# A change to a kernel

A Trainium2 kernel in raw Bass. Each change is traced through the code before it is run; then its result is given, and at the end why.

## The inputs

From the reference program:

~~~python
D_MODEL = 2048
BATCH = 1
SEQ = 256
DEPTH = 2
HEAD_DIM = 64
DIFF_HEADS = 8
DIFF_QK = 2 * DIFF_HEADS * HEAD_DIM
DIFF_V_DIM = 2 * HEAD_DIM
DIFF_V = DIFF_HEADS * DIFF_V_DIM
Q_BLOCK = 128
SWA_Q_HEADS = 16
SWA_KV_HEADS = 2
SWA_GROUP = SWA_Q_HEADS // SWA_KV_HEADS
SWA_WINDOW = 128
SWA_BLOCK = 128
SWA_Q = SWA_Q_HEADS * HEAD_DIM
SWA_KV = SWA_KV_HEADS * HEAD_DIM
EVEN_SPLITS = [DIFF_QK, DIFF_QK, DIFF_V, SWA_Q, SWA_KV, SWA_KV]
EVEN_IN = sum(EVEN_SPLITS)
MIX_WIDTH = DIFF_V + SWA_Q
LRU_WIDTH = D_MODEL
LRU_BLOCKS = 8
LRU_BLOCK_DIM = LRU_WIDTH // LRU_BLOCKS
CONV_WIDTH = 4
LRU_C = 8.0
D_FF = 4 * D_MODEL
N_EVEN = (DEPTH + 1) // 2
N_ODD = DEPTH // 2
EPS = 1e-6
DEPTH_2 = 1
ATTN_WIDTH = D_MODEL // 2
SSM_WIDTH = D_MODEL - ATTN_WIDTH
HEAD_DIM_2 = 128
N_HEADS = ATTN_WIDTH // HEAD_DIM_2
ROT_DIM = HEAD_DIM_2 // 4
ROPE_THETA = 500000.0
DILATED_PATTERNS = ((128, 1), (512, 4), (2048, 16))
ATT_BLOCK = 128
SSM_GROUP = 16
SSM_STATE = 64
DT_MIN = 1e-3
def setup_inputs(seed=0):
    out = dict(first_inputs(seed))
    for name, value in second_inputs(seed + 1).items():
        if name != "x":
            out[name + "_2"] = value
    return out
def setup_inputs(seed=0):
    import zlib
    import numpy as np
    out = dict(_drawn_inputs(seed))
    spreads = {}
    factors = {'even_sinks': 3.428,
     'odd_gate_b': 8.0,
     'norm1_g_2': 8.0,
     'a_re_2': 64.0,
     'a_im_2': 57.04,
     'log_dt_2': 64.0,
     'b_re_2': 64.0,
     'b_im_2': 64.0,
     'c_re_2': 64.0,
     'c_im_2': 64.0,
     'b_glu_2': 28.19,
     'norm2_g_2': 7.657,
     'final_g_2': 7.766}
    for name, (base, spread) in spreads.items():
        noise = np.random.default_rng([zlib.crc32(name.encode()), seed]).standard_normal(out[name].shape)
        drawn = base * np.exp(spread * noise) if base else spread * noise
        out[name] = __import__('jax').numpy.asarray(drawn.astype(out[name].dtype))
    for name, factor in factors.items():
        out[name] = (out[name] * factor).astype(out[name].dtype)
    return out
~~~

## The kernel

This version passes the check below. Parts that the changes do not touch are left out, as marked.

~~~python
from collections import namedtuple
from contextlib import ExitStack, contextmanager
import math
import numpy as np
import concourse.bass as bass
# ... lines 6 to 11 stand in the diff
P = 128
SEQ = 256
M = SEQ // P
D = 2048
KT = D // P
CH = 512
# ... lines 18 to 32 left out
C_ARE, C_AIM, C_LDT = 256, 288, 320
# ... lines 34 to 37 left out
SEMAPHORES = {
    "x_loaded0": "the first quarter of x's columns is in SBUF",
# ... lines 40 to 42 left out
    "loaded": "the identity and the first norm's gain are in SBUF (16 a DMA)",
    "rows_loaded": "the parameters that are turned are in SBUF (16 a DMA)",
    "params_loaded": "the other parameters are in SBUF (16 a DMA)",
    "masks_loaded": "the dilated attention's mask and counts are in SBUF",
# ... lines 47 to 53 left out
    "zeros_ready": "ht_h's first two tiles are zero",
    "rows_ready": "dt's rows stand beside the other parameters' rows",
    "eps_ready": "eps_col and guard are written",
    "params_turned": "the parameters are turned in PSUM",
    "col_ready": "the turned parameters, and exp(log dt), are in SBUF",
    "hi_ready": "scalar: the hi part of a unit is written",
    "lo_ready": "vector: the lo part of a unit is written, its slot of the ring is free",
    "unit_used": "tensor: the products with a unit are done, its hi and lo slots are free",
    "half_used": "tensor: the products of a chunk's first token tile are done",
    "half_free_act": "scalar has read a chunk's first token tile out of PSUM",
    "half_free_dve": "vector has read a chunk's first token tile out of PSUM",
    "psum_free_act": "scalar has read a chunk out of its PSUM pair",
    "psum_free_dve": "vector has read a chunk out of its PSUM pair",
    "staged": "vector: a chunk is staged for its turn (squared, gelu or rotary applied)",
# ... lines 68 to 73 stand in the diff
    "tot_ready": "vector: the tokens' sums of squares are added up",
    "root_ready": "scalar: root of the mean square + eps",
    "rs_ready": "vector: its reciprocal, the stage's rms factors",
    "gain_loaded0": "an even chunk of a gain is on all partitions (16 a chunk)",
    "gain_loaded1": "the same for an odd chunk",
    "gain_used": "vector: it is multiplied in",
    "x_ready": "vector: a chunk of the residual stream (of a token tile, in a lead with a norm) is up to date",
    "end_added": "vector: the first half of the last chunk's second token tile is added to x",
    "out_ready_dve": "vector: a chunk of the last two of a token tile is normed",
    "out_ready_act": "scalar: a chunk of the first two",
# ... lines 84 to 88 left out
    "a_qk_hi": "scalar: the hi parts of a pair of heads' q, and of its k in two blocks of a diagonal",
    "a_qk_lo": "vector: their lo parts",
    "a_scores": "tensor: scores of an item of the first layer's attention",
    "a_biased": "vector: scaled, masked, and their maximum is taken; their banks are free",
    "a_exp": "scalar: exp and its sums",
    "a_probs": "vector: the difference of a pair's probabilities, or 1 / sum with the sink",
    "a_scaled": "scalar: a window item's probabilities times 1 / sum",
    "a_turned": "tensor: the probabilities are turned in PSUM",
    "a_copied": "vector: and copied to SBUF",
    "a_mixed": "tensor: the product with v is in PSUM",
    "a_out": "scalar: and in SBUF",
    "o_root": "scalar: roots of the mean squares of some heads",
    "o_normed": "vector: these heads' outputs are normed",
    "o_turned": "tensor: and turned in PSUM",
    "o_hi": "scalar: their hi part",
    "o_lo": "vector: their lo part",
    "w_hi": "scalar: the hi part of two tiles of the window attention",
# ... lines 106 to 110 left out
    "gated": "gpsimd: input gate times xc of a part",
    "gate_free": "scalar: a gate of a part is out of PSUM",
# ... lines 113 to 116 left out
    "lru_driven": "vector: sqrt(1 - a^2) times the gated input of a part",
    "lru_scanned": "vector: the scan of a part",
    "lru_z": "vector: the scan times the y branch",
    "b_raw_loaded": "S5's B is in SBUF",
    "s5_dt": "scalar: exp(log dt)",
    "s5_asked": "gpsimd: the arguments of S5's exp and sin, and |lambda|^2",
    "s5_given": "scalar: their exp and sin",
    "s5_recip": "vector: 1 / |lambda|^2",
    "c_loaded": "a group's C is in SBUF (64 a group)",
    "b_padded": "gpsimd: a group's B and a B at their places among zeros",
    "b_turned": "tensor: these and C are turned in PSUM",
    "b_copied": "scalar: the turned B and a B are in SBUF",
    "c_copied": "scalar: the turned C is in SBUF",
    "c_scaled": "gpsimd: and C a",
    "k0_ready": "tensor: C B of a group is in PSUM",
    "k0_copied": "scalar: and in SBUF",
# ... lines 133 to 135 left out
    "rot_stored": "a group's rotations are",
    "b_zeroed": "gpsimd: b_w and decays are zero",
    "decayed": "scalar: a group's decays are in decays, zero at each state's first place",
    "b_loaded": "a group's B is back in SBUF (128 a group)",
    "cw_loaded": "a group's C is (16 a group)",
    "rot_loaded0": "an even group's rotations are (16 a group)",
    "rot_loaded1": "an odd group's rotations are (16 a group)",
# ... lines 143 to 145 left out
    "bu_summed": "vector: and its two parts are added up",
    "scanned": "vector: a group's scans",
    "rot_used": "vector: they are turned forth, the rotations are read",
# ... lines 149 to 155 left out
    "y_hi": "scalar: the hi part of two tiles of it",
    "y_lo": "vector: the lo part",
    "gate_ready": "scalar: the tanh of the glu's gate, of two tiles",
    "z_ready": "vector: four times the gate times gelu(y)",
    "z_hi": "scalar: the hi part of two tiles of that",
    "z_lo": "vector: the lo part",
    "d_scores": "tensor: scores of an item of the dilated attention",
    "d_biased": "vector: scaled, masked, and their maximum; the bank is free",
    "d_exp": "scalar: exp",
    "d_probs": "vector: times the counts, summed, 1 / sum",
    "d_scaled": "scalar: times 1 / sum",
# ... lines 167 to 177 left out
TILES = ((0, 0), (1, 0), (0, 1), (1, 1), (2, 0), (2, 1), (3, 0), (3, 1))
# ... lines 179 to 183 left out
    def add(self, name, k=1):
        self.n[name] = self.n.get(name, 0) + k
        return self.at(name)
    def any(self, name, back=0):
        return self.n.get(name, 0) > back
    def at(self, name, back=0):
        value = self.n.get(name, 0) - back
        return value if self.turn is None or not self.stride.get(name) else self.turn * self.stride[name] + value
    @contextmanager
    def loop(self, turn, trips, **stride):
        before = dict(self.n)
# ... lines 195 to 201 left out
def build(nc, i, out):
# ... lines 203 to 213 left out
    with ExitStack() as ctx:
        base = 18688
        K = 1024
        def at(name, offset, shape, dt=F32):
            return nc.alloc_sbuf_tensor_at(name, [P] + shape, dt, offset=base + int(offset * K))
# ... lines 219 to 224 left out
        xres, acc = at("xres", 128, [M, D]), at("acc", 144, [M, D])
        stg, tmp = at("stg", 160, [M, CH]), at("tmp", 164, [M, CH])
# ... lines 227 to 238 left out
        v_swa, k_swa = at("v_swa", 189, [M, P]), at("k_swa", 190, [2, SEQ])
        prow = at("prow", 190, [3, P])
        o_diff, junk = at("o_diff", 192, [M, 1024]), at("junk", 200, [P])
        qk0, v0 = at("qk0", 96, [24, SEQ]), at("v0", 120, [M, 1024])
# ... lines 243 to 247 left out
        qk2, v2, u2 = at("qk2", 96, [16, SEQ]), at("v2", 112, [M, 1024]), at("u2", 120, [8, SEQ])
# ... lines 249 to 258 left out
        h_re, t_1, t_2, g_re = (s5_v[:, j].rearrange("p (j n) -> p j n", j=4) for j in range(4))
        g_im, h_im = at("g_im", 187.5, [4, HALF])[:], at("h_im", 189.5, [4, HALF])[:]
        decays = at("decays", 200, [4, HALF])
        b_w, c_w = at("b_w", 177, [4, 2, P]), at("c_w", 185, [5, P])
# ... lines 263 to 268 stand in the diff
        turn_ps = ctx.enter_context(nc.psum_tensor("turn_ps", [P, 4, SEQ], F32))
        misc_ps = ctx.enter_context(nc.psum_tensor("misc_ps", [P, 2, CH], F32))
        scratch_b = nc.dram_tensor("scratch_b", (8, P, 4 * P), F32).ap()
        scratch_c = nc.dram_tensor("scratch_c", (8, P, 5 * P), F32).ap()
        scratch_r = nc.dram_tensor("scratch_r", (8, P, 8 * HALF), F32).ap()
        sems = {name: ctx.enter_context(nc.semaphore(name)) for name in SEMAPHORES}
# ... lines 275 to 283 left out
        ITEMS = [(pr, m) for pr in range(4) for m in range(M)]
# ... lines 285 to 292 left out
        def pairs(ap):
            return ap.rearrange("p k (two n) -> p k n two", two=2)
        def natural(ap):
            return ap.rearrange("p k (n two) -> p k n two", two=2)
# ... lines 297 to 300 left out
        HEADS = ([("window", pr, m) for pr in range(8) for m in range(M)]
                 + [("diff", pr, m) for pr in range(8) for m in range(M)])
# ... lines 303 to 325 left out
        def roots(a, e):
            return stat[:, SUB:SUB + 16].rearrange("p (m h) -> p m h", m=M)[:, :, a:e]
        class Program:
            BANKS = ((turn_ps[:].rearrange("p (a two) s -> p a (two s)", two=2), pair[0][:]), (pair[1][:], misc_ps[:]))
            TURNED = ("copy", "relu2", "gelu", "rope", "up", "kv")
            BY = {"kv": "psum_free_act", "copy": "psum_free_act", "relu2": "psum_free_act", "gelu": "psum_free_act",
                  "rope": "psum_free_act", "tokens": "psum_free_act", "silu": "psum_free_act",
                  "sum": "psum_free_dve", "first": "psum_free_dve", "up": "psum_free_dve", "add": "psum_free_dve", "set": "psum_free_dve", "into": "psum_free_dve"}
            STAGED = {"kv": "psum_free_act", "copy": "psum_free_act", "up": "psum_free_dve",
# ... lines 335 to 340 left out
                    with self.T.loop(turn, trips, **stride):
                        yield turn
            def nothing(self, *_, **__):
                pass
# ... lines 345 to 350 stand in the diff
                return 4 if prev.kind == "rope" or prev.kind == "gelu" == kind else min(3, units - 2)
            def lead_psum(self, k):
                if k % 3 == 0:
# ... lines 354 to 361 left out
            HALF = {"psum_free_act": "half_free_act", "psum_free_dve": "half_free_dve"}
# ... lines 363 to 365 left out
        class Sync(Program):
# ... lines 367 to 375 left out
            def params(self, step):
                if step == 0:
                    for dst, src in (
# ... lines 379 to 390 left out
                    ):
                        self.eng.dma_start(dst, src).then_inc(sems["rows_loaded"], 16)
                    return
                for dst, src in (
# ... lines 395 to 403 left out
                ):
                    self.eng.dma_start(dst, src).then_inc(sems["params_loaded"], 16)
            def unit(self, src, width=CH):
# ... lines 407 to 410 left out
                self.eng.dma_start(dst, src).then_inc(sems[f"raw{u % RAW_SLOTS}"], 16)
                self.T.add("unit")
            def chunk(self, kind, w, units=8, width=CH, lead=None, slot=None, prep=None, order=None, **_):
                src, t0, col0 = w
                if lead and lead.kind == "post":
                    self.T.add("x_ready", len(TILES))
                cols = slice(col0, col0 + width) if isinstance(col0, int) else bass.ds(col0, width)
                for j in range(units):
# ... lines 419 to 423 left out
                    tiles = slice(t0 + k, t0 + k + each) if isinstance(t0, int) else bass.ds(t0 + k, each)
                    self.unit(src[:, tiles, cols], width)
# ... lines 426 to 506 left out
            def final(self):
# ... lines 508 to 514 left out
                self.eng.wait_ge(sems["stored"], 16 * 4 * M)
        class Scalar(Program):
            unsquared = None
            def setup(self):
# ... lines 519 to 524 left out
                nc.scalar.activation(col[:, 0:32], misc_ps[:, 0, 0:32], ACT.Copy).then_inc(sems["col_ready"], 1)
# ... lines 526 to 537 left out
            def conv(self):
# ... lines 539 to 545 left out
                nc.scalar.activation(hi[:, r], raw[:, slot], ACT.Copy).then_inc(sems["hi_ready"], 1)
                T.add("unit")
            def evac(self, kind, ps, m, dst=None, width=CH):
                T, by = self.T, self.BY[kind]
# ... lines 550 to 553 left out
                if by == "psum_free_act":
# ... lines 555 to 572 left out
                    a.then_inc(sems[by if m else self.HALF[by]], 1)
                if m == 0:
                    return
                if kind == "gelu":
                    self.eng.wait_ge(sems[by], T.at(by))
                    nc.scalar.activation(tmp[:], stg[:], ACT.Square).then_inc(sems["gelu_a"], 1)
# ... lines 579 to 587 left out
            def square_sums(self, n):
                self.eng.wait_ge(sems["psum_free_dve"], self.T.at("psum_free_dve"))
                self.eng.wait_ge(sems["squared"], self.T.at("squared"))
                for m in range(M):
                    a = nc.scalar.activation(stg[:, m], acc[:, m, n * CH:(n + 1) * CH], ACT.Square,
# ... lines 593 to 595 left out
            def split(self, to):
# ... lines 597 to 600 left out
                    self.eng.wait_ge(sems["split_done"], T.at("split_done"))
# ... lines 602 to 606 left out
                elif to[0] == "lru":
                    pass
                elif to[0] in ("plain", "halves"):
                    self.eng.wait_ge(sems["turned"], T.at("turned"))
                    if to[0] == "plain":
                        a = nc.scalar.activation(to[1], turn_ps[:], ACT.Copy)
                    else:
                        a = nc.scalar.activation(to[1].rearrange("p k (two n) -> p k two n", two=2),
                                                 turn_ps[:].rearrange("p k (n two) -> p k two n", two=2), ACT.Copy)
                    a.then_inc(sems["split_done"], 1)
                    if to[0] == "halves" and not self.paired:
                        self.eng.wait_ge(sems["split_done"], T.at("split_done", -1))
                        self.pair_up(0)
                elif to[0] is not None:
                    self.eng.wait_ge(sems["turned"], T.at("turned"))
                    nc.scalar.activation(to[0], turn_ps[:], ACT.Copy).then_inc(sems["split_hi"], 1)
                    T.add("split_hi")
# ... lines 624 to 632 left out
            def split_conv(self, to):
                T, done = self.T, "conv_done" if to[0] == "conv" else "lru_z"
                self.eng.wait_ge(sems[done], T.add(done))
                nc.scalar.activation(ht_h[:, to[1]:to[1] + 4], conv_o[:], ACT.Copy, scale=1.0 if to[0] == "conv" else 0.5
                                     ).then_inc(sems["split_hi"], 1)
                T.add("split_hi")
            def chunk(self, kind, w, units=8, width=CH, prev=None, lead=None, to=None, dst=None, n=0, ss=True,
                      more=False, final=False, gate=None, lru=None, constant=False, slot=None, slot1=None, prep=None, bank=0,
                      stage=None, tail=False, parts=(), xlead=None, order=None, **_):
                T, ps = self.T, pair[bank]
                T.add("pe", units)
# ... lines 644 to 650 left out
                else:
                    at = self.turn_slot(prev, units, kind)
                    for j in range(units - AHEAD + 1 if tail else units):
                        if j == units - 1 and kind != "flip":
# ... lines 655 to 674 left out
                        if j == (0 if units == 4 else 1) and self.unsquared is not None:
# ... lines 676 to 679 left out
                        if j == (4 if units == 8 else 1) and stage is not None and n < NCH - 1:
                            for k in ((0, 1) if n == 0 else (n + 1,)):
                                name, l = STAGES[stage]
                                self.load_gain(4 * stage + k, i[name][l, k * CH:(k + 1) * CH])
# ... lines 684 to 690 stand in the diff
                        if j == 3 and prev and prev.kind == "flip":
                            self.flip_hi(prev)
                        if prev and (prev.to[0], j) in (("conv", at + 3), ("lru", at + 2)):
                            self.split_conv(prev.to)
# ... lines 695 to 698 left out
                        if j in (1, 2) and gate is not None:
                            self.gate(gate, j - 1)
# ... lines 701 to 712 left out
                    return
                if final:
                    return
                if kind in self.TURNED:
# ... lines 717 to 722 stand in the diff
                self.eng.wait_ge(sems["split_done"], T.at("split_done"))
                for half, banks in enumerate(self.BANKS[prev.width % 2]):
                    a = nc.scalar.activation(halves[:, half], banks[:, :, SEQ:2 * SEQ], ACT.Copy)
                a.then_inc(sems["flip_read"], 1)
            def flip_hi(self, prev):
                T = self.T
                self.eng.wait_ge(sems["staged"], T.add("staged"))
                nc.scalar.activation(prev.to[0], stg[:].rearrange("p m (f s) -> p (m f) s", s=SEQ), ACT.Copy
                                     ).then_inc(sems["split_hi"], 1)
                T.add("split_hi")
                T.add("split_done")
            def load_gain(self, q, src):
# ... lines 735 to 738 left out
                nc.scalar.dma_start(gains[q % 2], src.partition_broadcast(P)).then_inc(sems[f"gain_loaded{q % 2}"], 16)
# ... lines 740 to 783 left out
            def out_square(self, m):
                T, free = self.T, ("half_free_dve", "psum_free_dve")[m]
                self.eng.wait_ge(sems[free], T.at(free))
                self.eng.wait_ge(sems["squared"], T.at("squared"))
                nc.scalar.activation(stg[:, m], acc[:, m, 3 * CH:4 * CH], ACT.Square, accum_out=st(SS + 4 * m + 3)
                                     ).then_inc(sems["squared"], 1)
                T.add("squared")
            def x_square(self, half, m):
                T, w = self.T, 2 * CH
                self.eng.wait_ge(sems["x_ready"], T.n["x_base"] + TILES.index((2 * half + 1, m)) + 1)
                self.eng.wait_ge(sems["squared"], T.at("squared"))
                nc.scalar.activation(stg[:].rearrange("p m n -> p (m n)"), xres[:, m, half * w:(half + 1) * w], ACT.Square,
                                     accum_out=st(SSX + 4 * m + half)).then_inc(sems["squared"], 1)
                T.add("squared")
            def part_square(self, p):
                self.eng.wait_ge(sems["psum_free_dve"], self.T.at("psum_free_dve"))
                self.eng.wait_ge(sems["squared"], self.T.at("squared"))
                for m in range(M):
                    a = nc.scalar.activation(stg[:, m], xres[:, m, p * CH:(p + 1) * CH], ACT.Square,
# ... lines 803 to 805 left out
            def late_hi(self, lead, p, plain=False):
                T, src = self.T, self.late_psum(p, plain)
                for h in range(2):
                    self.eng.wait_ge(sems["turned"], T.add("turned"))
                    for k in range(2):
                        t = 4 * p + 2 * h + k
                        c = lead.gain_col + t
                        a = nc.scalar.activation(lead.x_hi[:, t], src[h][:, k], ACT.Copy, scale=col[:, c:c + 1])
                    a.then_inc(sems["split_hi"], 1)
                    T.add("split_hi")
# ... lines 816 to 821 left out
            def tile_hi(self, lead, p, m):
                T, src, tok = self.T, self.lead_psum(TILES.index((p, m))), slice(m * P, (m + 1) * P)
                for h in range(2):
# ... lines 825 to 829 left out
                    a.then_inc(sems["split_hi"], 1)
# ... lines 831 to 837 left out
            def first_hi(self, lead, n):
                T, src = self.T, self.part_psum(n)
                self.eng.wait_ge(sems["turned"], T.add("turned"))
                for k in range(4):
# ... lines 842 to 844 left out
                    if k % 2:
                        a.then_inc(sems["split_hi"], 1)
# ... lines 847 to 871 left out
            def gate(self, c, g):
# ... lines 873 to 927 left out
                    self.eng.wait_ge(sems["split_done"], self.T.at("split_done"))
# ... lines 929 to 984 left out
            def prepare(self, g, j):
                if j == 3 and g < 8:
# ... lines 987 to 992 left out
                    for ri in range(2):
                        turned = pair[1][:, 1, ri * P:(ri + 1) * P].rearrange("p (j h q) -> p j h q", h=2, q=16)
                        to = c_out[:, ri].rearrange("p (j h q) -> p j h q", h=2, q=16)
                        for h in range(2):
                            half = slice(64 * h, 64 * h + 64)
# ... lines 998 to 1017 left out
                    self.eng.wait_ge(sems["split_done"], self.T.at("split_done"))
# ... lines 1019 to 1065 left out
            def y_hi(self, n):
                tiles = slice(2 * Y_ORDER[n], 2 * Y_ORDER[n] + 2)
                self.eng.wait_ge(sems["y_gelu"], (1, 1, 2, 3)[n])
                nc.scalar.activation(natural(yt_h[:, tiles]), pairs(u2[:, tiles]), ACT.Copy).then_inc(sems["y_hi"], 1)
# ... lines 1070 to 1079 left out
            def glu_gate(self, half):
                self.eng.wait_ge(sems["unit_used"], self.glu_base + 4 * half + 4)
# ... lines 1082 to 1112 left out
            def final(self):
                T = self.T
                for m in range(M):
# ... lines 1116 to 1130 left out
                    for n in range(2):
                        y = acc[:, m, n * CH:(n + 1) * CH]
                        nc.scalar.activation(y, y, ACT.Copy, scale=st(RS + m)).then_inc(sems["out_ready_act"], 1)
                self.eng.wait_ge(sems["out_ready_act"], 4)
                nc.scalar.dma_start(out_v[:, 1, CH:2 * CH], acc[:, 1, CH:2 * CH]).then_inc(sems["stored"], 16)
        class Vector(Program):
# ... lines 1137 to 1153 left out
            def conv(self):
# ... lines 1155 to 1159 left out
                nc.vector.tensor_tensor(lo[:, r], raw[:, slot], hi[:, r].bitcast(F32),
                                        ALU.subtract).then_inc(sems["lo_ready"], 1)
                T.add("unit")
            def evac(self, kind, ps, m, dst=None, width=CH, pe=None):
                T, by = self.T, self.BY[kind]
                if m == 0:
                    self.half_chunk(kind)
                else:
                    T.add(by)
                if by == "psum_free_act":
                    if m == 0:
                        return
                    if kind == "relu2":
                        self.eng.wait_ge(sems[by], T.at(by))
                        nc.vector.tensor_tensor(stg[:], stg[:], stg[:], ALU.mult).then_inc(sems["staged"], 1)
                        T.add("staged")
                    elif kind == "gelu":
                        self.eng.wait_ge(sems["gelu_a"], T.add("gelu_a"))
                        nc.vector.scalar_tensor_tensor(tmp[:], tmp[:], GELU_1 / GELU_3, stg[:], ALU.add, ALU.mult
                                                       ).then_inc(sems["gelu_b"], 1)
                        T.add("gelu_b")
                    elif kind == "rope":
                        self.rope()
                    return
                if m == 0:
                    if kind == "up":
# ... lines 1186 to 1189 left out
                if kind == "up":
                    a = nc.vector.scalar_tensor_tensor(stg[:, m], ps[:, m], st(RS + m), stg[:, m], ALU.mult, ALU.mult)
                elif kind == "first":
                    a = nc.vector.tensor_scalar(dst[:, m], ps[:, m], st(RS2 + m), None, ALU.mult)
                elif kind == "sum":
                    a = nc.vector.scalar_tensor_tensor(dst[:, m], ps[:, m], st(RS2 + m), dst[:, m], ALU.mult, ALU.add)
                elif kind == "set":
# ... lines 1197 to 1199 left out
                a.then_inc(sems[by if m else self.HALF[by]], 1)
            def gelu_finish(self):
                T = self.T
                self.eng.wait_ge(sems["gelu_a"], T.add("gelu_a"))
                nc.vector.scalar_tensor_tensor(stg[:], tmp[:], 1.0, stg[:], ALU.add, ALU.mult).then_inc(sems["staged"], 1)
                T.add("staged")
            def rope(self):
                self.eng.wait_ge(sems["psum_free_act"], self.T.at("psum_free_act"))
                heads = stg[:].rearrange("p m (h d) -> p m h d", d=P)
                x1, x2 = heads[:, :, :, 0:16], heads[:, :, :, 16:32]
                q = tmp[:].rearrange("p m n -> p (m n)")[:, 0:512].rearrange("p (a m h d) -> p a m h d", a=4, m=M, h=4)
                for a, (xx, t) in enumerate(((x1, K_COS), (x2, K_SIN), (x2, K_COS), (x1, K_SIN))):
                    c = small[:, t:t + 32].rearrange("p (m d) -> p m d", m=M).unsqueeze(2).to_broadcast([P, M, 4, 16])
# ... lines 1213 to 1215 left out
                nc.vector.tensor_tensor(x1, q[:, 0], q[:, 1], ALU.subtract)
# ... lines 1217 to 1219 left out
            def split(self, to):
# ... lines 1221 to 1237 left out
                    a = nc.vector.tensor_copy(to[1], turn_ps[:, 0:to[1].shape[1]])
                else:
                    self.eng.wait_ge(sems["split_hi"], T.add("split_hi"))
# ... lines 1241 to 1246 stand in the diff
                for half, banks in enumerate(self.BANKS[prev.width % 2]):
                    a = nc.vector.tensor_tensor(sums[:, half], banks[:, :, 0:SEQ], sums[:, half], ALU.add)
                a.then_inc(sems["summed"], 1)
                T.add("summed")
            def flip_square(self, prev):
                T = self.T
                self.eng.wait_ge(sems["summed"], T.at("summed"))
                nc.vector.scalar_tensor_tensor(stg[:], stg[:], 0.0, stg[:], ALU.max, ALU.mult).then_inc(sems["staged"], 1)
                T.add("staged")
            def flip_lo(self, prev):
                T = self.T
                self.eng.wait_ge(sems["split_hi"], T.add("split_hi"))
                nc.vector.tensor_tensor(prev.to[1], stg[:].rearrange("p m (f s) -> p (m f) s", s=SEQ),
                                        prev.to[0].bitcast(F32), ALU.subtract).then_inc(sems["split_done"], 1)
# ... lines 1261 to 1279 left out
            def split_conv(self, to):
                T, kind, t0 = self.T, *to
                self.eng.wait_ge(sems["split_hi"], T.add("split_hi"))
                to_l, to_h = ht_l[:, t0:t0 + 4], ht_h[:, t0:t0 + 4].bitcast(F32)
                if kind == "conv":
                    a = nc.vector.tensor_tensor(to_l, conv_o[:], to_h, ALU.subtract)
                else:
                    a = nc.vector.scalar_tensor_tensor(to_l, conv_o[:], 0.5, to_h, ALU.mult, ALU.subtract)
                a.then_inc(sems["split_done"], 1)
            def chunk(self, kind, w, units=8, width=CH, prev=None, lead=None, to=None, dst=None, n=0, ss=True,
                      more=False, final=False, gate=None, lru=None, constant=False, slot=None, slot1=None, bank=0,
                      stage=None, tail=False, parts=(), xlead=None, order=None, **_):
                T, ps = self.T, pair[bank]
                T.add("pe", units)
# ... lines 1294 to 1300 left out
                else:
                    at = self.turn_slot(prev, units, kind)
                    for j in range(units - AHEAD + 1 if tail else units):
                        if j == units - 1 and kind != "flip":
# ... lines 1305 to 1309 left out
                        if lead and j == units - 3:
# ... lines 1311 to 1315 left out
                            self.heads_at(slot1 + j)
                        if order and j >= WINDOW_AT:
                            self.split_window(j - WINDOW_AT)
                        if j == 2 and final and n:
# ... lines 1320 to 1326 stand in the diff
                        if prev and prev.to[0] == "conv" and j in (at + 1, at + 2):
                            self.conv_tap(prev.to[1], j - at)
                        if prev and (prev.to[0], j) in (("conv", at + 3), ("lru", at + 2)):
                            self.split_conv(prev.to)
# ... lines 1331 to 1364 left out
            def post_lead(self, lead):
# ... lines 1366 to 1395 left out
                halves = st(SSX, 8).rearrange("p (m n) -> p m n", m=M)[:, :, 0:2]
                nc.vector.tensor_reduce(st(TOT, M), halves, AX_X, ALU.add).then_inc(sems["tot_ready"], 1)
# ... lines 1398 to 1400 left out
                nc.vector.reciprocal(st(RS, M), st(ROOT, M)).then_inc(sems["rs_ready"], 1)
                self.eng.wait_ge(sems["rs_ready"], T.add("rs_ready"))
                nc.vector.tensor_tensor(st(RS2, M), st(RS, M), st(RS, M), ALU.mult).then_inc(sems["dve_step"], 1)
# ... lines 1404 to 1415 left out
            def apply_gain(self, n):
# ... lines 1417 to 1419 left out
                nc.vector.tensor_tensor(acc[:, :, cols], acc[:, :, cols], gains[n % 2].unsqueeze(1).to_broadcast([P, M, CH]),
# ... lines 1421 to 1430 left out
            def tile_lo(self, lead, p, m):
                T, src, tok = self.T, self.lead_psum(TILES.index((p, m))), slice(m * P, (m + 1) * P)
                T.add("turned", 2)
                for h in range(2):
                    self.eng.wait_ge(sems["split_hi"], T.add("split_hi"))
# ... lines 1436 to 1440 left out
                    a.then_inc(sems["split_done"], 1)
# ... lines 1442 to 1463 left out
            def late_lo(self, lead, p, plain=False):
                T, src = self.T, self.late_psum(p, plain)
                T.add("turned", 2)
                for h in range(2):
                    self.eng.wait_ge(sems["split_hi"], T.add("split_hi"))
# ... lines 1469 to 1473 left out
                    a.then_inc(sems["split_done"], 1)
                    T.add("split_done")
            def first_lo(self, lead, n):
                T, src = self.T, Scalar.part_psum(self, n)
                T.add("turned")
                for k in range(4):
                    t = 4 * n + k
                    c = lead.gain_col + t
                    if k % 2 == 0:
                        self.eng.wait_ge(sems["split_hi"], T.add("split_hi"))
# ... lines 1484 to 1486 left out
                        a.then_inc(sems["split_done"], 1)
# ... lines 1488 to 1571 left out
            def pair_lo(self, p):
# ... lines 1573 to 1575 left out
                for s, k in enumerate(keys):
                    half = slice(64 * s, 64 * s + 64)
# ... lines 1578 to 1639 left out
            def split_window(self, n):
                t = 8 + 2 * n
                self.eng.wait_ge(sems["w_hi"], n + 1)
                nc.vector.tensor_tensor(xt_l[:, t:t + 2], qk0[:, 16 + 2 * n:18 + 2 * n],
                                        xt_h[:, t:t + 2].bitcast(F32), ALU.subtract).then_inc(sems["w_lo"], 1)
# ... lines 1645 to 1721 left out
            def add_parts(self, g):
                self.eng.wait_ge(sems["bu_used"], g + 1)
                nc.vector.tensor_tensor(t_1, t_1, t_2, ALU.add)
                nc.vector.tensor_tensor(g_im, g_im, g_re, ALU.subtract).then_inc(sems["bu_summed"], 1)
            def scan(self, g):
                self.eng.wait_ge(sems["bu_summed"], g + 1)
                self.eng.wait_ge(sems["decayed"], g + 1)
                for src, dst in ((t_1, t_2), (g_im, g_re)):
                    src, dst, by = (ap.rearrange("p j n -> p (j n)") for ap in (src, dst, decays[:]))
# ... lines 1731 to 1760 left out
            def y_lo(self, n):
                tiles = slice(2 * Y_ORDER[n], 2 * Y_ORDER[n] + 2)
                self.eng.wait_ge(sems["y_hi"], n + 1)
                nc.vector.tensor_tensor(natural(yt_l[:, tiles]), pairs(u2[:, tiles]),
                                        natural(yt_h[:, tiles]).bitcast(F32), ALU.subtract).then_inc(sems["y_lo"], 1)
# ... lines 1766 to 1775 left out
            def glu_product(self, n):
                half = n // 2
                if n % 2 == 0:
                    self.eng.wait_ge(sems["gate_ready"], half + 1)
                else:
                    self.eng.wait_ge(sems["psum_free_act"], self.gate_base + half + 1)
# ... lines 1782 to 1791 left out
            def item_bias(self, k):
# ... lines 1793 to 1800 left out
                src = misc_ps[:, b].rearrange("p (s c) -> p s c", s=2)[:, :, 0:keys]
# ... lines 1802 to 1829 left out
            def item_lo(self, k):
# ... lines 1831 to 1833 left out
                nc.vector.tensor_tensor(xt_l[:, t:t + 2, tok], turn_ps[:, 2:4, 0:P],
                                        xt_h[:, t:t + 2, tok].bitcast(F32), ALU.subtract).then_inc(sems["d_lo"], 1)
            def gained(self, n):
                T, cols = self.T, slice(n * CH, (n + 1) * CH)
                self.eng.wait_ge(sems["psum_free_dve"], T.at("psum_free_dve"))
                self.eng.wait_ge(sems[f"gain_loaded{n % 2}"], T.add(f"gain_loaded{n % 2}", 16))
                nc.vector.tensor_tensor(acc[:, :, cols], xres[:, :, cols],
                                        gains[n % 2].unsqueeze(1).to_broadcast([P, M, CH]), ALU.mult
                                        ).then_inc(sems["gain_used"], 1)
                T.add("gain_used")
            def final(self):
# ... lines 1845 to 1848 left out
                for m in range(M):
                    if m:
                        _, ps, _, dst, _, pe = self.unread
                        self.eng.wait_ge(sems["unit_used"], pe)
                        for half, told in enumerate(("end_added", "psum_free_dve")):
                            cols = slice(half * SEQ, half * SEQ + SEQ)
                            nc.vector.tensor_tensor(dst[:, m, cols], ps[:, m, cols], dst[:, m, cols], ALU.add
                                                    ).then_inc(sems[told], 1)
                        T.add("psum_free_dve")
# ... lines 1858 to 1868 left out
        class Tensor(Program):
# ... lines 1870 to 1907 left out
            def pair_free(self):
                T, last = self.T, self.last_by
                for name in ("psum_free_act", "psum_free_dve"):
                    if name == last:
                        self.eng.wait_ge(sems[self.HALF[name]], T.at(self.HALF[name]))
                    elif T.any(name):
# ... lines 1914 to 1918 left out
            def turn(self, prev):
                self.eng.wait_ge(sems[self.STAGED[prev.kind]], self.T.at(self.STAGED[prev.kind]))
                self.eng.wait_ge(sems["split_done"], self.T.at("split_done"))
                tiles = prev.to[2] if len(prev.to) > 2 else 4
                for k in range(tiles):
                    for m in range(M):
                        a = nc.tensor.transpose(turn_ps[:, k, m * P:(m + 1) * P], stg[:, m, k * P:(k + 1) * P],
# ... lines 1926 to 1929 left out
            def chunk(self, kind, w, x=None, units=8, width=CH, prev=None, lead=None, to=None, n=0, x_tiles=None,
                      slot=None, slot1=None, prep=None, bank=0, ready=None, tail=False, final=False, parts=(), order=None, **_):
                T, ps = self.T, pair[bank]
                if kind == "flip":
                    return self.flip_chunk(x, prev, to, n, units)
# ... lines 1935 to 1940 stand in the diff
                    self.pair_free()
                if prep == 8:
                    self.eng.wait_ge(sems["k0_copied"], 8)
                post = lead is not None and lead.kind == "post"
                if lead and lead.kind == "first":
                    self.lead_first(lead)
                at = self.turn_slot(prev, units, kind)
                head = 4 if post or units == 4 and tail else 1 if lead and lead.kind == "first" else 2
                end = 4 if tail else 2
                groups = [range(head)] + [range(j, j + 1) for j in range(head, units - end)]
                if head < units:
                    groups.append(range(units - end, units))
                for group in groups:
                    whole = len(group) == 1
                    for m in range(1 if whole else M):
                        if m and 0 in group:
                            self.other_half_free()
                        for j in group:
                            if j == at and m == 0:
                                self.turn(prev)
                            if j == units - end and m == 0 and prev and kind in ("add", "set", "into", "sum", "first"):
                                self.eng.wait_ge(sems["split_done"], T.at("split_done"))
# ... lines 1963 to 1968 left out
                            elif m == 0 and lead:
                                self.lead_wait(lead, j)
                            if tail and not final and (m, j) == (1, units - 1):
                                self.turn_tile(0)
                            self.part_wait(ready, j, m)
                            self.unit(x, ps, self.tile(x_tiles, width, order[j] if order else j), j == 0, j == units - 1, width,
# ... lines 1975 to 2005 left out
            def flip_chunk(self, x, prev, to, n, units):
# ... lines 2007 to 2013 left out
                self.eng.wait_ge(sems["split_done"], self.settled)
                at = self.turn_slot(prev, units, "flip")
                for j in range(units):
# ... lines 2017 to 2022 left out
                    for part in ((0, 1), (2, 3)) if j == 0 else ((0, 1, 2, 3),):
                        for k in range(KU):
                            t, s = KU * j + k, j == 0 and k == 0
                            for f in part:
# ... lines 2027 to 2029 left out
                                nc.tensor.matmul(ps, h[:, k, cols], xt_hl[:, t].rearrange("p two s -> p (two s)"), start=s,
                                                 stop=False)
                        for k in range(KU):
                            t, e = KU * j + k, j == units - 1 and k == KU - 1
# ... lines 2034 to 2047 left out
                self.eng.wait_ge(sems["split_done"], self.T.n["lead_base"] + before + j % 2 + 1)
            def turn_x(self, p):
# ... lines 2050 to 2052 left out
                self.eng.wait_ge(sems["psum_free_dve"], T.at("psum_free_dve"))
                if p == 3:
                    self.eng.wait_ge(sems["split_done"], T.n["lead_base"] + 2)
# ... lines 2056 to 2067 left out
                self.eng.wait_ge(sems["split_done"], T.n["lead_base"] + 2 * p)
# ... lines 2069 to 2082 left out
                self.eng.wait_ge(sems["split_done"], T.n["lead_base"] + (2 * k - 4 if k >= 3 else 0))
# ... lines 2084 to 2096 left out
                    self.eng.wait_ge(sems["split_done"], self.T.n["lead_base"] + 1 + j)
# ... lines 2098 to 2116 left out
                    self.eng.wait_ge(sems["split_done"], T.n["lead_base"] + 2 * (n - 1))
# ... lines 2118 to 2127 left out
                self.eng.wait_ge(sems["split_done"], T.at("split_done"))
# ... lines 2129 to 2167 left out
            def head_turn(self, k):
# ... lines 2169 to 2175 left out
                src, heads = (scores, 2) if kind == "window" else (probs, 1)
# ... lines 2177 to 2207 left out
                    self.eng.wait_ge(sems["split_done"], self.T.at("split_done"))
# ... lines 2209 to 2292 left out
                    self.eng.wait_ge(sems["split_done"], self.T.at("split_done"))
# ... lines 2294 to 2305 left out
                    self.eng.wait_ge(sems["split_done"], self.T.at("split_done"))
# ... lines 2307 to 2355 left out
        class Pool(Program):
# ... lines 2357 to 2373 left out
            def s5_params(self, step):
# ... lines 2375 to 2383 left out
                are, aim = col[:, C_ARE:C_ARE + 32], col[:, C_AIM:C_AIM + 32]
# ... lines 2385 to 2469 left out
            def prepare(self, g):
# ... lines 2471 to 2511 left out
                nc.gpsimd.tensor_tensor(cb, cb, t2, ALU.subtract).then_inc(sems["c_scaled"], 1)
# ... lines 2513 to 2564 left out
        def model(e):
# ... lines 2566 to 2585 left out
                e.chunk("add", (w_even_out, 0, n * CH), x=XT, x_tiles=(0, 2, 4, 6), units=4, dst=acc_cols(n), n=n,
                        more=n < NCH - 1, slot1=OUT_DIFF + 4 * n, ready="diff" if n == 0 else None, stage=0,
                        tail=n == NCH - 1)
            mlp_stage(e, 0, Lead("post", C_PRE_MLP, 4, *XT))
            prev = None
            for c in range(4):
                prev = e.chunk("copy", (w_odd_in, 0, D + c * CH), x=XT, prev=prev, to=("conv", 4 * c), constant=c == 1,
                               lead=Lead("post", C_PRE_MIX + KT, 4, *XT) if c == 0 else None,
                               gate=c - 2 if c >= 2 else None)
                if c:
                    e.gates(c - 1)
            for c in range(4):
                prev = e.chunk("gelu", (w_odd_in, 0, c * CH), x=XT, prev=prev, to=("lru", 4 * c),
                               gate=c + 2 if c < 2 else None, lru=c)
# ... lines 2600 to 2674 left out
~~~

## The check

Each version is built for the chip and then run in the instruction-level simulator with its race detector on. The run must end, and the outputs must be finite and agree with the reference within bounds. A version can fail by a data race, a semaphore race, a deadlock, NaN or inf, wrong values, a read of memory that it has not written, or a refusal by the build. The simulator fills memory that was never written with NaN and refuses most reads of bytes that still belong to an earlier tile.

## Change 1, to the kernel above

~~~diff
--- before.py
+++ after.py
@@ -6,6 +6,8 @@
 from concourse import mybir
 F32 = mybir.dt.float32
 F32R = mybir.dt.float32r
+BF16 = mybir.dt.bfloat16
+U16 = mybir.dt.uint16
 ALU = mybir.AluOpType
 ACT = mybir.ActivationFunctionType
 AX_X = mybir.AxisListType.X
@@ -68,6 +70,9 @@
     "turned": "tensor: a staged chunk, or a part of x, is turned in PSUM",
     "split_hi": "scalar: the hi part of turned features is written",
     "split_done": "vector: their lo part too (or scalar: they are copied), the turned PSUM is free",
+    "up_parted": "vector: the upper and the lower two bytes of gate times up stand apart",
+    "up_turned": "their transposes are in SBUF (16 a chunk)",
+    "up_joined": "vector: and stand side by side again",
     "flip_read": "scalar: the right halves of a chunk that comes out turned are in stg",
     "summed": "vector: the two halves of a chunk that comes out turned are added up, its four banks are free",
     "squared": "scalar: sums of squares of a chunk, or of a token tile of it, are written, tmp is free",
@@ -263,6 +268,7 @@
         u_pair = at("u_pair", 181, [4, 2, HALF])
         states = [h_re, h_im]
         glu_z = [at("glu_z0", 192, [4, SEQ]), at("glu_z1", 196, [4, SEQ])]
+        planes, turned_two, joined = at("planes", 176, [4 * CH], U16), at("turned_two", 180, [16, P], U16), at("joined", 184, [4, SEQ])
         yt_h, yt_l = at("yt_h", 144, [8, SEQ], F32R), at("yt_l", 152, [8, SEQ], F32R)
         assert base + int(205.5 * K) <= 229344
         pair = [ctx.enter_context(nc.psum_tensor(f"pair{k}", [P, M, CH], F32)) for k in range(2)]
@@ -345,6 +351,8 @@
             setup = params = chunk = gates = s5_params = glu = final = mix_at = heads_at = prepare = nothing
             def turn_slot(self, prev, units, kind):
                 if prev is None or prev.kind == "flip":
+                    return -1
+                if prev.kind == "up" and isinstance(self, Tensor):
                     return -1
                 if prev.to[0] == "conv":
                     return 2
@@ -684,7 +692,12 @@
                         if j == 3 and final and n < NCH - 1:
                             for k in ((0, 1) if n == 0 else (n + 1,)):
                                 self.load_gain(16 + k, i["final_g_2"][k * CH:(k + 1) * CH])
-                        if j == at:
+                        if prev and prev.kind == "up":
+                            if j == 2:
+                                self.up_turn()
+                            if j == (6 if units == 8 else 4):
+                                self.up_hi(prev)
+                        elif j == at:
                             self.split(prev.to)
                         if j == 0 and prev and prev.kind == "flip":
                             self.flip_read(prev)
@@ -717,6 +730,15 @@
                     return Pending(kind, ps, to, width)
                 if kind in ("add", "set", "sum", "first") and ss:
                     self.unsquared = n
+            def up_turn(self):
+                self.eng.wait_ge(sems["up_parted"], self.T.add("up_parted"))
+                nc.scalar.dma_start_transpose(turned_two[:].bitcast(BF16), planes[:].bitcast(BF16)).then_inc(sems["up_turned"], 16)
+            def up_hi(self, prev):
+                T = self.T
+                self.eng.wait_ge(sems["up_joined"], T.add("up_joined"))
+                nc.scalar.activation(prev.to[0], joined[:], ACT.Copy).then_inc(sems["split_hi"], 1)
+                T.add("split_hi")
+                T.add("split_done")
             def flip_read(self, prev):
                 T, halves = self.T, stg[:].rearrange("p m (f s) -> p m f s", s=SEQ)
                 self.eng.wait_ge(sems["unit_used"], self.flip_pe)
@@ -1241,6 +1263,29 @@
                     a = nc.vector.tensor_tensor(to[1], turn_ps[:], to[0].bitcast(F32), ALU.subtract)
                 a.then_inc(sems["split_done"], 1)
                 T.add("split_done")
+            def up_part(self):
+                T = self.T
+                self.eng.wait_ge(sems["psum_free_dve"], T.at("psum_free_dve"))
+                two = stg[:].rearrange("p m n -> p (m n)").bitcast(U16).rearrange("p (n two) -> p n two", two=2)
+                for half in range(2):
+                    a = nc.vector.tensor_copy(planes[:, half * M * CH:(half + 1) * M * CH], two[:, :, half])
+                a.then_inc(sems["up_parted"], 1)
+                T.add("up_parted")
+            def up_join(self):
+                T = self.T
+                self.eng.wait_ge(sems["up_turned"], T.add("up_turned", 16))
+                two = joined[:].rearrange("p k s -> p (k s)").bitcast(U16).rearrange("p (k m t two) -> p m k t two", k=4, m=M, two=2)
+                for half in range(2):
+                    src = turned_two[:, 8 * half:8 * half + 8].rearrange("p (m k) t -> p m k t", m=M)
+                    a = nc.vector.tensor_copy(two[:, :, :, :, half], src)
+                a.then_inc(sems["up_joined"], 1)
+                T.add("up_joined")
+            def up_lo(self, prev):
+                T = self.T
+                self.eng.wait_ge(sems["split_hi"], T.add("split_hi"))
+                nc.vector.tensor_tensor(prev.to[1], joined[:], prev.to[0].bitcast(F32), ALU.subtract
+                                        ).then_inc(sems["split_done"], 1)
+                T.add("split_done")
             def flip_sum(self, prev):
                 T, sums = self.T, stg[:].rearrange("p m (f s) -> p m f s", s=SEQ)
                 self.eng.wait_ge(sems["flip_read"], T.at("summed") + 1)
@@ -1320,7 +1365,14 @@
                             self.gained(n - 1)
                         if j == (0 if units == 4 else 3) and stage is not None and n:
                             self.apply_gain(n - 1)
-                        if j == at:
+                        if prev and prev.kind == "up":
+                            if j == 0:
+                                self.up_part()
+                            if j == (5 if units == 8 else 3):
+                                self.up_join()
+                            if j == (6 if units == 8 else 4):
+                                self.up_lo(prev)
+                        elif j == at:
                             self.split(prev.to)
                         if prev and prev.kind == "flip" and j in (1, 2, 4):
                             {1: self.flip_sum, 2: self.flip_square, 4: self.flip_lo}[j](prev)
@@ -1935,6 +1987,8 @@
                 if prev and prev.kind == "flip":
                     T.add("split_done")
                     self.eng.wait_ge(sems["summed"], T.at("summed", 1))
+                if prev and prev.kind == "up":
+                    T.add("split_done")
                 if bank:
                     self.eng.wait_ge(sems["psum_free_act"], T.at("psum_free_act", 1))
                 else:
~~~

### Trace

1. Hunks in order.
   - Dtypes `BF16` and `U16`.
   - Semaphores `up_parted`, `up_turned`, `up_joined`.
   - SBUF `planes` (176 K), `turned_two` (180 K), `joined` (184 K), each 4 KiB a partition.
   - `turn_slot` returns -1 on Tensor after an "up" chunk.
   - Scalar: `up_turn` at j 2, `up_hi` at j 6 or 4.
   - Scalar bodies: a DMA transpose `planes` to `turned_two`, and a copy of `joined` into `prev.to[0]`.
   - Vector bodies: `up_part`, `up_join`, `up_lo`.
   - Vector calls at j 0, 5 or 3, 6 or 4.
   - Tensor: `T.add("split_done")` at chunk start after an "up".

2. Sizes. `planes` is 4*512 uint16 = 4096 bytes, 176 to 180 K. `turned_two` is 16*128*2 = 4096 bytes, 180 to 184 K. `joined` is 4*256*4 = 4096 bytes, 184 to 188 K. They end below `v_swa` at 189 K and well inside the asserted 205.5 K, so the total does not grow. The printed aliases are `b_w` (177), `u_pair` (181), `c_w` (185) and `g_im` (187.5), which are S5 buffers. Whether another tensor live during the gated MLP lies there is in left-out lines. That remains a small risk.

3. Element mapping. `two[:, :, half]` has 1024 elements, index m*512 + k*128 + f. It goes to `planes[half*1024 : ...]`, so 128-column block b = 8*half + 4*m + k. A transpose by 128-column blocks gives `turned_two[f, b, t] = planes[t, b*128+f]`. The join takes `turned_two[:, 8*half:8*half+8]` as `(m k) t` and writes uint16 position `(k m t two)`, so `joined[f, k, m*128+t]` gets its own half. For half=1, m=1, k=2 the block is 14 on both sides. The old path wrote `turn_ps[:, k, m*P:(m+1)*P]` from `stg[:, m, k*P:(k+1)*P]`, the same layout.

4. Are the byte moves exact? The copies are uint16 to uint16. The Trainium skill gives fp32 internal arithmetic on VectorE, exact below 2^24, so 65535 survives. The operands have a partition dim and at most three free dims. The written `joined` is SBUF, so the narrow-write rule of PSUM does not apply.

5. Is the DMA legal? It is issued by `nc.scalar.dma_start_transpose`, SBUF to SBUF, seen as 2-byte bf16, 128 partitions. The Trainium skill on DMA transposes asks for HWDGE (SP or ACT), an SBUF destination, a 2-byte dtype, partitions in multiples of 16 and 32-byte alignment. Base 18688 = 584*32, and 176 K and 180 K are multiples of 32. All hold. A second transposing stream would corrupt data, but every printed transpose DMA is on Scalar's queue. The builder's acceptance of the 3-D destination is not shown.

6. Do low halves seen as bf16 cause NaN? The low 16 bits of an fp32 value are near arbitrary, so about one in 256 reads as a bf16 with all exponent bits set. A transpose moves bytes, and the next read is as uint16, so the joined fp32 values are the original finite ones. A simulator that checked DMA operands for finiteness would object; no printed line shows such a check. This is the suspicion with most weight that does not close fully.

7. First up chunk, waits. `up_part` waits `psum_free_dve >= T.at("psum_free_dve")`, the same value that `STAGED["up"]` gave to `turn`. Whether "up" is evacuated before the next chunk's j 0 rests on left-out lines. The second copy increments `up_parted` to 1. Both copies run on VectorE, which is strict FIFO. Scalar waits 1, then the DMA adds 16 to `up_turned`. Vector waits 16, and `up_joined` becomes 1. Scalar waits 1, writes `prev.to[0]` and increments `split_hi`. Vector waits for that and increments `split_done`. The second round uses 2, 32, 2. Only one DMA is in flight on `up_turned`, because the second `up_turn` needs a `up_parted` that follows the first join on Vector. No partial count can mislead.

8. Buffer reuse. `planes` is rewritten after `up_join` waited for the full 16, so the DMA has read it. `turned_two` is rewritten by a DMA whose Scalar wait on `up_parted` follows the earlier join. `joined` is rewritten after `up_lo`, which itself followed `split_hi` from the only other reader. `stg` is next written by Scalar, which has passed the `up_parted` wait by j 2.

9. Tile reuse in `prev.to`. Formerly Tensor's `turn` ordered the overwrite after earlier products. Now the chain is `up_parted` after the evacuation of the up chunk, whose PSUM is complete only after that chunk's last matmul. Matmuls complete in program order, so earlier products that read the old tiles are done.

10. Does Tensor see the new tiles? With `prev` "up" and a down kind, Tensor waits `split_done` at `j == units - end`. The added `T.add("split_done")` makes that value include this chunk. For units=8 and end 2 it falls at j 6; Vector and Scalar finish at their j 6. For older groups, `turn` used to wait for the previous `split_done`. Now, for example in a gate chunk with `prev` up, `up_lo` at j 6 precedes Vector's lo part of the next chunk's unit 2. Tensor takes `lo_ready` for its units, so a later down chunk is ordered behind it.

11. Counters. `turn` is not reached on Tensor (at is -1) and `split` is not called on Scalar or Vector for "up", so `turned` drops on all three. `split_done` is added once on Scalar, Vector and Tensor, and `split_hi` once on Scalar and Vector, as `flip_hi` and `flip_lo` do. If up chunks stood in a register loop with explicit strides, new names would need theirs; `at` adds the turn only where `self.stride.get(name)`. The model lines for this MLP are left out, so this stays open.

12. Could `up_hi` never run? For units=4, j ends at 3 and the branch `else 4` is missed, leaving Tensor waiting on `split_done` for ever. For units=6 it falls at j 4 = units - 2, just where Tensor waits. The constant 4 with join at 3 fits 6 units and not 4. The printed units=4 chunk (`w_even_out`) has no `prev`. No printed chunk pairs "up" with 4 units.

13. Cycle check at j 5. Vector blocks on the DMA, which Scalar issued at j 2 after only `up_parted` from Vector j 0. Tensor needs no `split_done` for units before 6. At j 6 Scalar needs `up_joined` from Vector j 5, and Vector then needs `split_hi`. The order is acyclic.

14. Weighing. No certain fault follows from the printed lines. Open points are the bf16 view of arbitrary low halves, hidden overlaps at 176 to 188 K, and hidden loop strides. The riskiest new access is the DMA from `planes` into `turned_two`. It is closed by `wait_ge(sems["up_parted"], ...)` before it and the full-16 wait on `up_turned` after it. The forecast is a pass, with NaN from the bf16 view or a hidden race as the next possibilities.

Verdict before the run: it passes the check (chance of passing: 62 in 100).

### Result

The version produced NaN or inf.

~~~text
NonfiniteError: planes_115 has 520 nan elements, 0.1983642578125%
~~~

## Trying a fix

Step 6 found it. The 520 NaN elements are 0.198 percent of the 128*2048 = 262144 elements of `planes`, near one in 256 of the lower-half plane. `planes[:].bitcast(BF16)` presents integers as floats; the transpose must instead carry them as `U16`, keeping every byte.

~~~diff
--- before.py
+++ after.py
@@ -733,5 +733,5 @@
             def up_turn(self):
                 self.eng.wait_ge(sems["up_parted"], self.T.add("up_parted"))
-                nc.scalar.dma_start_transpose(turned_two[:].bitcast(BF16), planes[:].bitcast(BF16)).then_inc(sems["up_turned"], 16)
+                nc.scalar.dma_start_transpose(turned_two[:], planes[:]).then_inc(sems["up_turned"], 16)
             def up_hi(self, prev):
                 T = self.T
~~~

Both operands keep their declared uint16 type, which has no NaN pattern, and sizes, layout and semaphore counts stay as traced. The new risk is the type: the Trainium skill names bf16 and fp16 for the microcode transpose, so the build may refuse uint16, although the element size is the same. Left-out tensors at 176 to 188 K or an ordering fault that the NaN stopped from showing may still follow. The weight is moderately on a pass. Chance of passing: 64 in 100.

The patched version passed the check.

The pass confirms that `dma_start_transpose` takes uint16 here and that the check finds no overlap or ordering fault behind the NaN. The same bytes move by the same DMA, so the patch only quiets the check on a type and gives up nothing of the change. "must instead carry them as `U16`" is too strong: an encoding free of NaN patterns would also do. The patched version was not run on a chip.

## Why change 1 failed

The deciding rule comes from the number format: a 16-bit pattern is NaN in bf16 when its exponent bits are all ones and its mantissa bits are not all zero, while uint16 has no such pattern. Before the change, `stg` was turned by TensorE as whole fp32 values, so no half was ever read as a float. The Trainium skill's page on DMA says that the X-bar reorders data and lists bf16 and fp16 as its 2-byte dtypes; uint16 passed the check only, not a run on a chip.

The trace in hindsight. Step 6 reached the right place and then let it go: "A simulator that checked DMA operands for finiteness would object; no printed line shows such a check." The check as stated lists NaN or inf among the failures, apart from its demand that the outputs be finite. The step had the rate for an all-ones exponent but did not multiply it out. Over 131072 low halves it gives about 512 NaN or inf, so meeting one was practically certain once the operand was inspected. Step 14 then ranked it beside hidden overlaps and forecast a pass.

Step 7 rests the first copy's completion on "strict FIFO" and the second copy's increment. `flip_sum` in the first kernel signals two VectorE instructions the same way, and the patched version keeps it.

Step 12's branch for 4 units stands unchanged in the patched version, and no printed chunk reaches it after an "up".

To carry over. When a change passes raw bytes on under a float dtype, such as the 16-bit halves of fp32 values, count how many bit patterns read as NaN or inf in that dtype. Under a checker that inspects intermediate values, carry raw bytes in a type without such patterns, such as an integer.
